# A change to a kernel

A Trainium2 kernel in raw Bass. Each change is traced through the code before it is run; then its result is given, and at the end why.

## The inputs

From the reference program:

~~~python
D_MODEL = 1024
BATCH = 1
SEQ = 512
DEPTH = 2
N_A_LAYERS = DEPTH // 2
N_B_LAYERS = DEPTH - N_A_LAYERS
NORM_EPS = 1e-6
RWKV_HEAD = 64
RWKV_HEADS = D_MODEL // RWKV_HEAD
DECAY_LORA = max(32, int(round(1.8 * (D_MODEL ** 0.5) / 32)) * 32)
AAA_LORA = max(32, int(round(1.8 * (D_MODEL ** 0.5) / 32)) * 32)
GATE_LORA = max(32, int(round(0.6 * (D_MODEL ** 0.8) / 32)) * 32)
GN_EPS = RWKV_HEAD * 1e-5
N_SHIFT_MIX = 6
DIL_PATTERNS = ((128, 1), (512, 4), (2048, 16))
N_DIL_GROUPS = len(DIL_PATTERNS)
DIL_HEADS = 8
DIL_HEAD_DIM = 64
Q_WIDTH = N_DIL_GROUPS * DIL_HEADS * DIL_HEAD_DIM
ATTN_OUT_WIDTH = DIL_HEADS * DIL_HEAD_DIM
N_EXPERT_GROUPS = 4
EXPERTS_PER_GROUP = 4
N_EXPERTS = N_EXPERT_GROUPS * EXPERTS_PER_GROUP
TOP_K_INNER = 2
EXPERT_HIDDEN = D_MODEL // 2
kernel_name = "yoco_rwkv7_dilated_hmoe"
~~~

The reference program's inputs, by name, type and shape:

~~~text
x: float32 [1, 512, 1024]
norm_mix_g: float32 [2, 1024]
norm_ffn_g: float32 [2, 1024]
rwkv_mu: float32 [1, 6, 1024]
rwkv_w_r: float32 [1, 1024, 1024]
rwkv_w_k: float32 [1, 1024, 1024]
rwkv_w_v: float32 [1, 1024, 1024]
rwkv_w0: float32 [1, 1024]
rwkv_w1: float32 [1, 1024, 64]
rwkv_w2: float32 [1, 64, 1024]
rwkv_a0: float32 [1, 1024]
rwkv_a1: float32 [1, 1024, 64]
rwkv_a2: float32 [1, 64, 1024]
rwkv_g1: float32 [1, 1024, 160]
rwkv_g2: float32 [1, 160, 1024]
rwkv_k_k: float32 [1, 1024]
rwkv_k_a: float32 [1, 1024]
rwkv_r_k: float32 [1, 16, 64]
rwkv_ln_w: float32 [1, 1024]
rwkv_ln_b: float32 [1, 1024]
rwkv_w_o: float32 [1, 1024, 1024]
kv_norm_g: float32 [1024]
w_kv: float32 [1024, 3072]
attn_w_q: float32 [1, 1024, 1536]
attn_w_o: float32 [1, 512, 1024]
moe_w_grp: float32 [2, 1024, 4]
moe_b_grp: float32 [2, 4]
moe_w_exp: float32 [2, 1024, 16]
moe_b_exp: float32 [2, 16]
moe_w_gate: float32 [2, 16, 1024, 512]
moe_w_up: float32 [2, 16, 1024, 512]
moe_w_down: float32 [2, 16, 512, 1024]
final_norm_g: float32 [1024]
~~~

## The kernel

This version passes the check below. Parts that the changes do not touch are left out, as marked.

~~~python
import concourse.bass as bass
from concourse import mybir
from contextlib import ExitStack
fp32 = mybir.dt.float32
i32 = mybir.dt.int32
fp32r = mybir.dt.float32r
ALU = mybir.AluOpType
ACT = mybir.ActivationFunctionType
AX = mybir.AxisListType
P = 128
T = 512
D = 1024
J = T // P
KT = D // P
HD = 64
H = D // HD
LORA = 64
GLORA = 160
C = 64
NC = T // C
# ... lines 21 to 27 left out
        self.eng, self.sem, self.base, self.n = eng, sem, 0, 0
    def inc(self, ins):
        ins.then_inc(self.sem, 1)
        self.n += 1
        return ins
    def wait(self):
        self.eng.wait_ge(self.sem, self.base + self.n)
# ... lines 35 to 38 left out
        self.before, self.per = self.base + self.n, per
# ... lines 40 to 56 left out
    def sb(self, name, shape, dt=fp32):
        return self.enter_context(self.nc.sbuf_tensor(self.stage + name, shape, dt))
    def ps(self, name, shape, dt=fp32):
        return self.enter_context(self.nc.psum_tensor(self.stage + name, shape, dt))
    def sem(self, name):
        self.sems.append(self.nc.alloc_semaphore(self.stage + name))
        return self.sems[-1]
def rwkv_project(nc, io, g, rw):
    with Scope(nc, "project") as s:
# ... lines 66 to 78 left out
        flat = lambda t: t[:, :, :].rearrange("p a b -> p (a b)")
# ... lines 80 to 91 left out
        bank = g["bank"]
# ... lines 93 to 132 left out
                nc.vector.scalar_tensor_tensor(out=xtemp[:, kt % 2, :], in0=xx[:, kt, :], scalar=g["par"][:, mu + kt:mu + kt + 1],
                                               in1=xT[:, kt, 1:T + 1], op0=ALU.mult, op1=ALU.add).then_inc(temp_ok, 1)
# ... lines 135 to 182 left out
        def _(pe):
            pe.wait_ge(par_in, 16 * 9)
            nc.tensor.transpose(bank[7][:, 0:P], parrow[:, :], g["ident"][:, :]).then_inc(par_tr, 1)
# ... lines 186 to 189 left out
                    ins = nc.tensor.transpose(bank[kt][:, P * j:P * j + P], xhat[:, j, P * kt:P * kt + P], g["ident"][:, :])
# ... lines 191 to 200 left out
            for i, (name, mu) in enumerate(order):
# ... lines 202 to 225 left out
                elif name in ORDER:
                    q = ORDER.index(name)
                    for half in range(2):
                        for kh in range(2):
# ... lines 230 to 233 left out
                            for m in range(4):
                                v = u + 4 * half + m
                                b = begin(v) if kh == 0 else bank[v % 8]
                                for kt in range(4):
# ... lines 238 to 242 left out
                                    last = nc.tensor.matmul(b[:, :], al, ch, start=False, stop=kh == 1 and kt == 3)
# ... lines 244 to 247 left out
                elif name in "wa":
# ... lines 249 to 252 left out
                    for kt in range(KT):
                        mix(kt)
                        last = nc.tensor.matmul(b[0:LORA, :], l1[:, kt, :], x[:, kt, :], start=kt == 0, stop=kt == KT - 1)
# ... lines 256 to 329 left out
        def _(dve):
            dve.wait_ge(par_tr, 1)
            nc.vector.tensor_copy(g["par"][:, :], bank[7][:, 0:P]).then_inc(par_ok, 1)
# ... lines 333 to 341 left out
                nc.vector.tensor_scalar(xT[:, kt, 1:T + 1], bank[kt][:, :], g["par"][:, GMIX + kt:GMIX + kt + 1], None, ALU.mult).then_inc(ev_t, 1)
# ... lines 343 to 349 left out
            def mix(name, free):
                if free:
                    dve.wait_ge(unit, free)
                at = MU + KT * dict(order)[name]
                for kt in range(KT):
                    nc.vector.scalar_tensor_tensor(out=xm[:, kt, :], in0=xx[:, kt, :], scalar=g["par"][:, at + kt:at + kt + 1],
                                                   in1=xT[:, kt, 1:T + 1], op0=ALU.mult, op1=ALU.add).then_inc(mixed, 1)
# ... lines 357 to 378 left out
def rwkv_operands(nc, io, g, rw):
    with Scope(nc, "operands") as s:
        r, k, w, a, n, e1, e2, tmp = (rw[x] for x in ["r", "k", "w", "a", "n", "e1", "e2", "tmp"])
# ... lines 382 to 386 left out
        bank = g["bank"]
        small, n_ok, sq_ok, sum_ok, root_ok, cs_ok, ex_ok = map(s.sem, ["small", "n_ok", "sq_ok", "sum_ok", "root_ok", "cs_ok", "ex_ok"])
        pool_order, sel_ok, rcp_ok, spread_ok, na_ok, nn_ok, rate_ok, k_ok, rk_ok, bonus_mm, order, exp_ok = map(s.sem, ["pool_order", "sel_ok", "rcp_ok", "spread_ok", "na_ok", "nn_ok", "rate_ok", "k_ok", "rk_ok", "bonus_mm", "dve_order", "exp_ok"])
        block = s.enter_context(nc.Block())
        @block.vector
        def _(dve):
            ch = Chain(dve, order)
            par = g["par"]
# ... lines 395 to 397 left out
            nc.vector.tensor_scalar(omk[:, :], par[:, KA_:KA_ + KT], -1.0, 1.0, ALU.mult, ALU.add).then_inc(small, 1)
            for i in range(2):
                nc.vector.tensor_scalar(hsel[:, :, i], par[:, RK_:RK_ + KT], g["blockones"][:, HD * i:HD * i + 1], None, ALU.mult).then_inc(small, 1)
            for m in range(KT):
                nc.vector.tensor_scalar(n[:, m, :], k[:, m, :], par[:, KK_ + m:KK_ + m + 1], None, ALU.mult).then_inc(n_ok, 1)
            ch.wait()
            for m in range(KT):
                nc.vector.tensor_tensor_scan(e1[:, m, :], reset[:, :], w[:, m, :], 0.0, ALU.mult, ALU.add).then_inc(cs_ok, 1)
# ... lines 406 to 408 left out
            for m in range(KT):
                dve.wait_ge(rate_ok, m + 1)
                dve.wait_ge(n_ok, m + 1)
                dve.wait_ge(sq_ok, m + 1)
                nc.vector.tensor_tensor(k[:, m, :], k[:, m, :], tmp[:, m, :], ALU.mult).then_inc(k_ok, 1)
            for m in range(KT):
                dve.wait_ge(spread_ok, m + 1)
                nc.vector.tensor_tensor(n[:, m, :], n[:, m, :], bank[m][:, :], ALU.mult).then_inc(nn_ok, 1)
            for m in range(KT):
                dve.wait_ge(k_ok, m + 1)
# ... lines 419 to 427 stand in the diff
            for m, pattern, per_partition in ((of_head[:, :, :], [[P, KT], [-HD, H]], 1), (to_head[:, :, :], [[P, KT], [1, P]], -HD)):
                ch.link(nc.gpsimd.memset(m, 1.0))
                ch.link(nc.gpsimd.affine_select(out=m, in_=m, compare_op=ALU.is_ge, fill=0.0, base=0, pattern=pattern, channel_multiplier=per_partition))
                nc.gpsimd.affine_select(out=m, in_=m, compare_op=ALU.is_ge, fill=0.0, base=HD - 1, pattern=[[-a, b] for a, b in pattern],
                                        channel_multiplier=-per_partition).then_inc(sel_ok, 1)
            for m in range(KT):
                pool.wait_ge(cs_ok, m + 1)
                nc.gpsimd.tensor_tensor(w[:, m, :], e1[:, m, :], w[:, m, :], ALU.subtract).then_inc(ex_ok, 1)
# ... lines 436 to 443 left out
        def _(act):
            par = g["par"]
            for m in range(KT):
                nc.scalar.activation(tmp[:, m, :], k[:, m, :], ACT.Square, scale=par[:, KK_ + m:KK_ + m + 1]).then_inc(sq_ok, 1)
            act.wait_ge(sum_ok, 1)
            nc.scalar.activation(norms[:, :], bank[0][0:H, :], ACT.Sqrt).then_inc(root_ok, 1)
            act.wait_ge(small, 3)
            for m in range(KT):
                nc.scalar.activation(tmp[:, m, :], a[:, m, :], ACT.Identity, scale=par[:, KA_ + m:KA_ + m + 1], bias=omk[:, m:m + 1]).then_inc(rate_ok, 1)
            act.wait_ge(ex_ok, KT)
            nc.scalar.activation(w[:, :, :], w[:, :, :], ACT.Exp, scale=DECAY).then_inc(exp_ok, 1)
            act.wait_ge(nn_ok, KT)
            nc.scalar.activation(e2[:, :, :], e1[:, :, :], ACT.Exp, scale=-DECAY).then_inc(exp_ok, 1)
            act.wait_ge(exp_ok, 2)
            nc.scalar.activation(e1[:, :, :], e1[:, :, :], ACT.Exp, scale=DECAY).then_inc(exp_ok, 1)
        @block.tensor
        def _(pe):
            pe.wait_ge(sel_ok, 2)
            for m in range(KT):
                pe.wait_ge(sq_ok, m + 1)
                last = nc.tensor.matmul(bank[0][0:H, :], of_head[:, m, :], tmp[:, m, :], start=m == 0, stop=m == KT - 1)
            last.then_inc(sum_ok, 1)
            pe.wait_ge(rcp_ok, 1)
            for m in range(KT):
                nc.tensor.matmul(bank[m][:, :], to_head[:, m, :], norms[:, :], start=True, stop=True).then_inc(spread_ok, 1)
            pe.wait_ge(small, 3)
            pe.wait_ge(nn_ok, 1)
            for m in range(KT):
                pe.wait_ge(rk_ok, m + 1)
                for j in range(J):
# ... lines 474 to 692 stand in the diff
        big = lambda x: rw[x][:, :, :].rearrange("p a b -> p (a b)").rearrange("p (j d) -> p j d", j=J)
        y, v, gate, sq, zT = big("r"), big("k"), big("w"), big("a"), rw["n"]
        ring = [rw[x][:, :, :] for x in ["e1", "e2"]]
        lnw, lnb = (rw["tmp"][:, 2 * i:2 * i + 2, :].rearrange("p a b -> p (a b)") for i in range(2))
        mu = s.sb("mu", [P, J, H])
        var = s.sb("var", [P, J, H])
        bank = g["bank"]
        v_in, g_in, lnw_in, lnb_in, bonus_ok = map(s.sem, ["v_in", "g_in", "lnw_in", "lnb_in", "bonus_ok"])
# ... lines 701 to 703 left out
        z_ok, tr, ev_a, ev_d, o_done, h_ok, pool_order = map(s.sem, ["z_ok", "tr", "ev_a", "ev_d", "o_done", "h_ok", "pool_order"])
# ... lines 705 to 708 left out
        def _(sp):
            tiles = lambda d: d.rearrange("(p j) d -> p j d", j=J)
            sp.dma_start(y, tiles(io["y_dram"])).then_inc(y_in, 16)
            sp.dma_start(v, tiles(io["v_dram"])).then_inc(v_in, 16)
            sp.dma_start(lnb, io["rwkv_ln_b"].to_broadcast([P, D])).then_inc(lnb_in, 16)
            sp.dma_start(lnw, io["rwkv_ln_w"].to_broadcast([P, D])).then_inc(lnw_in, 16)
# ... lines 715 to 719 left out
        def _(dve):
            dve.wait_ge(y_in, 16)
            ch = Chain(dve, order)
            for j in range(J):
                nc.vector.tensor_reduce(out=mu[:, j, :], in_=split(y, j), axis=AX.X, op=ALU.add).then_inc(mu_ok, 1)
# ... lines 725 to 772 left out
        def _(pe):
# ... lines 774 to 776 left out
                    ins = nc.tensor.transpose(bank[kt][:, P * j:P * j + P], y[:, j, P * kt:P * kt + P], g["ident"][:, :])
# ... lines 778 to 782 left out
            for u in range(2 * J):
                for kt in range(KT):
                    last = nc.tensor.matmul(bank[u][:, :], zT[:, kt, P * (u // 2):P * (u // 2) + P], ring[u % 2][:, kt, :], start=kt == 0, stop=kt == KT - 1)
                last.then_inc(o_done, 1)
def moe(nc, io, g, layer):
    h, bank = g["h"], g["bank"]
    NE, NG, EG = 16, 4, 4
# ... lines 790 to 872 left out
                ins = nc.tensor.transpose(bank[kt // 4][:, P * (kt % 4):P * (kt % 4) + P], xg[:, P * kt:P * kt + P], g["ident"][:, :])
# ... lines 874 to 878 left out
                ins = nc.tensor.transpose(bank[4][:, P * kt:P * kt + P], hid[:, P * kt:P * kt + P], g["ident"][:, :])
# ... lines 880 to 1184 left out
                    ins = nc.tensor.transpose(bank[kt][:, P * j:P * j + P], xn[:, j, P * kt:P * kt + P], g["ident"][:, :])
# ... lines 1186 to 1194 left out
                ins = nc.tensor.transpose(bank[1][:, (NG + NE) * j:(NG + NE) * (j + 1)], lgT[:, P * j:P * j + P], g["ident"][0:NG + NE, 0:NG + NE])
# ... lines 1196 to 1200 left out
            nc.tensor.transpose(bank[2][:, 0:NE * J], tokrow[:, :], g["ident"][0:NE * J, 0:NE * J]).then_inc(tok_tr, 1)
# ... lines 1202 to 1234 left out
def attention(nc, io, g):
    h, bank = g["h"], g["bank"]
    G, AH = 3, 8
# ... lines 1238 to 1240 left out
    with Scope(nc, "attn") as s:
# ... lines 1242 to 1247 left out
        smb, prb, pTb = (s.sb(x, [P, 2, T]) for x in ["scores", "probs", "pT"])
# ... lines 1249 to 1251 left out
        mask = [s.sb("mask0", [P, J, T]), s.sb("mask1", [P, P]), s.sb("mask2", [P, P])]
# ... lines 1253 to 1260 left out
        pool_order, mask_ok, res_mm, m2_ok, s_done, sm_ok, max_ok, p_ok, t_done, pt_ok, o_done, o_ev = map(
            s.sem, ["pool_order", "mask_ok", "res_mm", "m2_ok", "s_done", "sm_ok", "max_ok", "p_ok", "t_done", "pt_ok", "o_done", "o_ev"])
# ... lines 1263 to 1294 left out
        def split_lo(dve, n):
            dve.wait_ge(hi_ok, n + 1)
            for k in range(4):
                ins = nc.vector.scalar_tensor_tensor(out=wlo[n % 2][:, k, :], in0=raw_of(n)[:, k, :], scalar=gain(n, k) if n < NP else 1.0,
# ... lines 1299 to 1401 left out
        def _(dve):
# ... lines 1403 to 1462 left out
            for gi in range(G):
                ins = V.tensor_tensor(negm[:, gi, :, :], negm[:, gi, :, :], least[:, :, :], ALU.subtract)
# ... lines 1465 to 1496 left out
        def _(pe):
# ... lines 1498 to 1500 left out
                    ins = nc.tensor.transpose(bank[kt][:, P * j:P * j + P], xhat[:, j, P * kt:P * kt + P], g["ident"][:, :])
# ... lines 1502 to 1507 left out
            def scores(u):
                gi, hh, js = units[u]
                rows = slice(HD * (hh % 2), HD * (hh % 2) + HD)
                if u >= 2:
                    pe.wait_ge(sm_ok, u - 1)
                b = bank[4 + u % 2]
                for i, j in enumerate(js):
                    q = qT[gi][rows, hh // 2, P * j:P * j + P]
                    out, k = (b[:, :], kT[gi][rows, hh // 2, :]) if gi == 0 else (b[:, P * i:P * i + P], kT[gi][rows, hh // 2, P * j:P * j + P])
                    ins = nc.tensor.matmul(out, q, k, start=True, stop=True)
                ins.then_inc(s_done, 1)
# ... lines 1519 to 1523 left out
                    ins = nc.tensor.transpose(bank[6][:, P * i:P * i + P], pr[u % 2][:, P * i:P * i + P], g["ident"][:, :])
# ... lines 1525 to 1541 left out
            for n, (gi, kind, kh) in enumerate(pieces):
                pe.wait_ge(lo_ok, n + 1)
                for i in range(4):
# ... lines 1545 to 1551 left out
                    for k in range(4):
# ... lines 1553 to 1555 left out
                        last = three_passes(bank_of(u)[:, :], a, c, kh == 0 and k == 0, kh == 1 and k == 3)
# ... lines 1557 to 1581 left out
                    ins = nc.tensor.transpose(bank[b][:, P * j:P * j + P], oacc[0][:, j, P * b:P * b + P], g["ident"][:, :])
# ... lines 1583 to 1618 left out
def build(nc, io, out):
    top = Scope(nc, "all")
    with top:
        g = {
            "ident": top.sb("ident", [P, P]), "par": top.sb("par", [P, P]), "eps": top.sb("eps", [P, 2]),
            "blockones": top.sb("blockones", [P, P]), "chmask": top.sb("chmask", [P, P]), "upper": top.sb("upper", [P, P]), "ones": top.sb("ones", [P, P]), "h": top.sb("h", [P, J, D]),
            "ident2": top.sb("ident2", [P, C]), "down4": top.sb("down4", [P, 4]), "base16": top.sb("base16", [P, 16]), "tokid": top.sb("tokid", [P, J]), "ints": top.sb("ints", [P, 16], i32), "lowmask": top.sb("lowmask", [P, C]), "bonus": top.sb("bonus", [P, J, H]), "ss": top.sb("ss", [P, J]),
            "bank": [top.ps(f"bank{i}", [P, 512]) for i in range(8)],
# ... lines 1627 to 1633 left out
        io["y_dram"] = nc.dram_tensor("y_dram", [T, D], fp32).ap()
        io["v_dram"] = nc.dram_tensor("v_dram", [T, D], fp32).ap()
        with nc.Block() as block:
            @block.gpsimd
            def _(pool):
# ... lines 1639 to 1652 left out
                keep(g["ident"][:, :], 1.0, ALU.not_equal, 0, -1, 1)
                keep(g["upper"][:, :], 0.0, ALU.is_ge, -1, 1, -1)
                for rows, base in ((P, C), (C, 0)):
                    for x in range(2):
                        keep(g["chmask"][0:rows, C * x:C * x + C], 0.0, ALU.is_ge, base - 1 + x, 1, -1)
                for i in range(2):
                    keep(g["lowmask"][HD * i:HD * i + HD, :], 0.0, ALU.is_ge, -1, -1, 1)
                for i in range(2):
                    ch.link(nc.gpsimd.tensor_copy(g["ident2"][HD * i:HD * i + HD, :], g["ident"][HD * i:HD * i + HD, HD * i:HD * i + HD]))
                    ch.link(nc.gpsimd.memset(g["blockones"][HD * i:HD * i + HD, HD * i:HD * i + HD], 1.0))
        with Scope(nc, "rwkv") as s:
            rw = {n: s.sb("rw_" + n, [P, KT, T]) for n in "rkwa"}
# ... lines 1665 to 1671 stand in the diff
        if _STAGE >= 2:
            moe(nc, io, g, 0)
        if _STAGE >= 3:
            attention(nc, io, g)
        if _STAGE >= 4:
            moe(nc, io, g, 1)
# ... lines 1678 to 1698 left out
    arrays, io = {}, {}
# ... lines 1700 to 1702 left out
        io[name] = nc.dram_tensor(f"in_{name}_dram", a.shape, _mybir.dt.from_np(a.dtype), kind="ExternalInput").ap()
# ... lines 1704 to 1707 left out
~~~

## The check

Each version is built for the chip and then run in the instruction-level simulator with its race detector on. The run must end, and the outputs must be finite and agree with the reference within bounds. A version can fail by a data race, a semaphore race, a deadlock, NaN or inf, wrong values, a read of memory that it has not written, or a refusal by the build. The simulator fills memory that was never written with NaN and refuses most reads of bytes that still belong to an earlier tile.

## Change 1, to the kernel above

~~~diff
--- before.py
+++ after.py
@@ -419,9 +419,6 @@
                 nc.vector.tensor_tensor(tmp[:, m, :], r[:, m, :], k[:, m, :], ALU.mult).then_inc(rk_ok, 1)
             dve.wait_ge(bonus_mm, 1)
             nc.vector.tensor_copy(g["bonus"][:, :, :], bank[0][:, 0:J * H].rearrange("p (j h) -> p j h", j=J))
-            dve.wait_ge(exp_ok, 3)
-            for i in range(2):
-                nc.vector.tensor_copy(rw["pc"][:, :, KT * i:KT * i + KT].rearrange("p c m -> p m c"), e1[HD * i:HD * i + HD, :, C - 1:T:C])
         @block.gpsimd
         def _(pool):
             ch = Chain(pool, pool_order)
@@ -474,219 +471,341 @@
                     last = nc.tensor.matmul(bank[0][:, H * j + 2 * m:H * j + 2 * m + 2], tmp[:, m, j:T:J], hsel[:, m, :], start=True, stop=True)
             last.then_inc(bonus_mm, 1)
 def rwkv_chunks(nc, io, g, rw):
-    PAIRS, GP = H // 2, 4
+    GP = 4
     with Scope(nc, "chunks") as s:
         r, k, w, a, n, e1, e2, tmp = (rw[x] for x in ["r", "k", "w", "a", "n", "e1", "e2", "tmp"])
         tf = tmp[:, :, :].rearrange("p a b -> p (a b)")
-        AR, BK, BKS = (tf[:, 1024 * i:1024 * i + 1024].rearrange("p (m x t) -> p m x t", m=KT, x=2) for i in range(3))
-        first = s.sb("first", [P, H, 2 * C])
-        second = s.sb("second", [P, H, 2 * C])
-        pw = [s.sb(f"pw{i}", [P, PAIRS, 2, C]) for i in range(2)]
-        qq = s.sb("qq", [P, PAIRS, C])
-        be = s.sb("be", [P, PAIRS, 2, C])
-        sv = s.sb("sv", [P, H, HD])
-        zv = s.sb("zv", [P, H, HD])
-        decayed = s.sb("decayed", [C, H, HD])
-        ybuf = s.sb("ybuf", [P, H, HD])
+        four = [tf[:, 1024 * i:1024 * i + 1024].rearrange("p (m x t) -> p m x t", m=KT, x=2) for i in range(4)]
+        AR, BK = four[0:3], four[3]
+        hf = g["h"][:, :, :].rearrange("p a b -> p (a b)")
+        NB = [hf[:, 1536 * i:1536 * i + 1536].rearrange("p (m x t) -> p m x t", m=KT, x=3) for i in range(2)]
+        V = [hf[:, 3072 + 512 * i:3584 + 512 * i].rearrange("p (m v) -> p m v", m=KT) for i in range(2)]
+        KS = [s.sb(f"ks{i}", [P, KT, 2, C]) for i in range(2)]
+        BT = [s.sb(f"bt{i}", [P, KT, HD]) for i in range(2)]
+        KTR = [s.sb(f"kt{i}", [P, KT, HD]) for i in range(2)]
+        pw = [s.sb(f"pw{i}", [P, KT, 2, C]) for i in range(2)]
+        qa = [s.sb(f"qa{i}", [P, GP, C]) for i in range(2)]
+        qb = [[s.sb(f"qb{i}{x}", [P, GP, C]) for x in range(2)] for i in range(2)]
+        sv, zb, ub, ybuf = (s.sb(x, [P, KT, HD]) for x in ["sv", "zb", "ub", "ybuf"])
         bank = g["bank"]
-        names = ["ar_ok", "bk_ok", "bks_ok", "lh_ok", "mm_done", "n_done", "t_done", "tm_ok", "me_ok", "ne_ok", "te_ok", "q_ok", "pow_done", "q_done",
-                 "q_ev", "pow_ev", "o1_done", "z_ev", "yp_ev", "fe_done", "fe_ev_d", "fe_ev_a", "o2_done", "so_ev", "dec_ok", "v_in", "y_st"]
-        sem = {x: s.sem(x) for x in names}
-        setup = s.sem("setup")
-        heads = lambda b: slice(b, H, 2)
+        PER = {"setup": 1, "ar_ok": 2, "bk_ok": 2, "q0_ok": 3,
+               "sc0_done": 1, "sc1_done": 1, "bt_done": 1, "kt_done": 2, "zv_done": 1, "pow_done": 5, "q_done": 5,
+               "zs_done": 1, "u_done": 1, "cross_done": 1, "svp_done": 1, "su_done": 1, "rec_done": 1,
+               "nb_ok": 2, "ks_ok": 2, "n_ok": 2, "q_ok": 15, "s_ok": 2, "pw_d": 1,
+               "pw_a": 9, "z_ok": 2, "u_ok": 2, "y_ok": 2, "bt_ok": 2, "kt_ok": 2,
+               "v_in0": 64, "v_in1": 64, "y_st": 64}
+        sem = {x: s.sem(x) for x in PER}
         half = lambda b: slice(C * b, C * b + C)
         pairs = lambda gr: slice(GP * gr, GP * gr + GP)
+        cols = lambda m, width, at=0: slice(at + width * (m % GP), at + width * (m % GP) + width)
         spread = lambda t, m: t.rearrange("p (x t) -> p x t", x=1).to_broadcast([t.shape[0], m, t.shape[1]])
-        QUARTERS = [0, 2, 1, 3]
-        q_after = lambda lv, gr: 2 * (lv - 1) + gr + 1
-        pow_after = lambda lv, gr: 2 * lv + gr + 1
+        heads = [(m, b) for i in range(GP) for m in (i, GP + i) for b in range(2)]
+        side = lambda m, b: b ^ (m // GP)
+        other = lambda m, b: 1 - side(m, b)
+        at_level = lambda m, b, lv: side(m, b) ^ (m // GP & lv & 1)
+        first_of = lambda m: m % GP == 0
+        last_of = lambda m: m % GP == GP - 1
+        pw_a_after = lambda lv, gr: (2 * lv if lv else 1) + (gr if lv else 0)
+        def wait(eng, name, c, k):
+            if c * PER[name] + k > 0:
+                eng.wait_ge(sem[name], c * PER[name] + k)
+        def inc(ins, name):
+            return ins.then_inc(sem[name], 16 if name[:2] in ("v_", "y_") and name != "y_ok" else 1)
         block = s.enter_context(nc.Block())
-        def waiter(eng, c):
-            def wait(name, per, k):
-                if c * per + k:
-                    eng.wait_ge(sem[name], c * per + k)
-            return wait
         @block.sync
         def _(sp):
-            for c in range(NC):
-                wait = waiter(sp, c)
-                wait("o2_done", 2, 0)
-                src = io["v_dram"][slice(c * C, c * C + C), :]
-                sp.dma_start(sv[C:P, :, :].rearrange("p h v -> p (h v)"), src).then_inc(sem["v_in"], 16)
-                sp.dma_start(zv[C:P, :, :].rearrange("p h v -> p (h v)"), src).then_inc(sem["v_in"], 16)
-                wait("so_ev", 4, 4)
-                sp.dma_start(io["y_dram"][slice(c * C, c * C + C), :], ybuf[C:P, :, :].rearrange("p h v -> p (h v)")).then_inc(sem["y_st"], 16)
-            sp.wait_ge(sem["y_st"], 16 * NC)
+            def tokens(d, c, gr, b):
+                return d[C * c:C * c + C, :].rearrange("t (m x v) -> t m x v", x=2, v=HD)[:, pairs(gr), b, :]
+            for c in range(NC + 2):
+                if c < NC:
+                    if c >= 2:
+                        wait(sp, "rec_done", c - 2, 1)
+                    for lanes in range(2):
+                        for gr in range(2):
+                            inc(sp.dma_start(V[c % 2][half(lanes), pairs(gr), :], tokens(io["v_dram"], c, gr, lanes ^ gr ^ 1)), f"v_in{c % 2}")
+                if c >= 2:
+                    wait(sp, "y_ok", c - 2, 2)
+                    for lanes in range(2):
+                        for gr in range(2):
+                            inc(sp.dma_start(tokens(io["y_dram"], c - 2, gr, lanes ^ gr), ybuf[half(lanes), pairs(gr), :]), "y_st")
+            wait(sp, "y_st", NC, 0)
         @block.gpsimd
         def _(pool):
-            nc.gpsimd.memset(sv[0:C, :, :], 0.0).then_inc(setup, 1)
-            pool.wait_ge(setup, 1)
-            nc.gpsimd.memset(second[C:P, :, C:2 * C], 0.0).then_inc(setup, 1)
-            pool.wait_ge(setup, 2)
+            inc(nc.gpsimd.memset(sv[:, :, :], 0.0), "setup")
             for c in range(NC):
-                wait = waiter(pool, c)
-                wait("t_done", 2, 0)
-                wait("n_done", 1, 0)
                 at = slice(c * C, c * C + C)
-                nc.gpsimd.tensor_tensor(BK[:, :, 0, :], a[:, :, at], e2[:, :, at], ALU.mult).then_inc(sem["bk_ok"], 1)
-                nc.gpsimd.tensor_tensor(BK[:, :, 1, :], k[:, :, at], e2[:, :, at], ALU.mult).then_inc(sem["bk_ok"], 1)
-                last_decay = e1[:, :, c * C + (C - 1):c * C + C].to_broadcast([P, KT, C])
-                for i in range(2):
-                    wait("bk_ok", 2, i + 1)
-                    nc.gpsimd.tensor_tensor(BKS[:, :, i, :], BK[:, :, i, :], last_decay, ALU.mult).then_inc(sem["bks_ok"], 1)
-                wait("lh_ok", 2, 0)
-                nc.gpsimd.tensor_tensor(AR[:, :, 0, :], n[:, :, at], w[:, :, at], ALU.mult).then_inc(sem["ar_ok"], 1)
-                nc.gpsimd.tensor_tensor(AR[:, :, 1, :], r[:, :, at], e1[:, :, at], ALU.mult).then_inc(sem["ar_ok"], 1)
-                wait("ar_ok", 2, 2)
-                wait("o1_done", 2, 0)
-                for i in range(2):
-                    nc.gpsimd.tensor_copy(first[0:C, 8 * i:8 * i + 8, :], AR[half(i), :, :, :].rearrange("p m x t -> p m (x t)")).then_inc(sem["lh_ok"], 1)
-                    wait("lh_ok", 2, i + 1)
-                wait("so_ev", 4, 0)
-                for i in range(2):
-                    nc.gpsimd.tensor_tensor(decayed[:, i::2, :], sv[0:C, i::2, :],
-                                            rw["pc"][:, c:c + 1, KT * i:KT * i + KT].rearrange("p a (m x) -> p (a m) x", x=1).to_broadcast([C, KT, HD]),
-                                            ALU.mult).then_inc(sem["dec_ok"], 1)
-                    wait("dec_ok", 2, i + 1)
-                wait("ne_ok", 1, 1)
-                for gr in range(2):
-                    nc.gpsimd.tensor_tensor(qq[:, pairs(gr), :], pw[0][:, pairs(gr), 0, :], spread(g["ident2"][:, :], GP), ALU.add).then_inc(sem["q_ok"], 1)
+                wait(pool, "q0_ok", c, 0)
+                if c >= 3:
+                    wait(pool, "rec_done", c - 3, 1)
+                inc(nc.gpsimd.tensor_tensor(AR[c % 3][:, :, 0, :], n[:, :, at], w[:, :, at], ALU.mult), "ar_ok")
+                inc(nc.gpsimd.tensor_tensor(AR[c % 3][:, :, 1, :], r[:, :, at], e1[:, :, at], ALU.mult), "ar_ok")
+                if c >= 1:
+                    wait(pool, "kt_done", c - 1, 2)
+                inc(nc.gpsimd.tensor_tensor(BK[:, :, 0, :], a[:, :, at], e2[:, :, at], ALU.mult), "bk_ok")
+                inc(nc.gpsimd.tensor_tensor(BK[:, :, 1, :], k[:, :, at], e2[:, :, at], ALU.mult), "bk_ok")
+                if c >= 2:
+                    wait(pool, "u_done", c - 2, 1)
+                wait(pool, "nb_ok", c, 1)
+                inc(nc.gpsimd.tensor_tensor(qa[c % 2][:, :, :], NB[c % 2][:, pairs(0), 1, :], spread(g["ident2"][:, :], GP), ALU.add), "q0_ok")
+                wait(pool, "nb_ok", c, 2)
+                for x in range(2):
+                    wait(pool, "q0_ok", c, x + 1)
+                    inc(nc.gpsimd.tensor_tensor(qb[c % 2][1][half(1 - x), :, :], NB[c % 2][half(x), pairs(1), 1, :], spread(g["ident2"][half(x), :], GP), ALU.add), "q0_ok")
         @block.scalar
         def _(act):
-            for c in range(NC):
-                wait = waiter(act, c)
-                for b in range(2):
-                    wait("t_done", 2, b + 1)
-                    src = bank[6 + b][:, :].rearrange("p (m r k) -> p m r k", m=GP, r=2)
-                    for par in range(2):
-                        nc.scalar.activation(be[half(par), pairs(b), 0, :], src[0:C, :, par, :], ACT.Copy).then_inc(sem["te_ok"], 1)
-                        nc.scalar.activation(second[C:P, 8 * par + GP * b:8 * par + GP * b + GP, 0:C], src[C:P, :, par, :], ACT.Copy).then_inc(sem["te_ok"], 1)
-                for lv in range(5):
+            def power(c, lv, gr):
+                wait(act, "pow_done", c, lv + 1)
+                hi = 2 if lv < 4 else 1
+                src = bank[gr][:, :].rearrange("p (m x t) -> p m x t", m=GP, x=2)
+                inc(nc.scalar.activation(pw[lv % 2][:, pairs(gr), 0:hi, :], src[:, :, 0:hi, :], ACT.Copy), "pw_a")
+            def strip(dst, b, at, name):
+                inc(nc.scalar.activation(dst, bank[b][:, at:at + 256].rearrange("p (m v) -> p m v", m=GP), ACT.Copy), name)
+            def turned(c):
+                if c >= 2:
+                    wait(act, "rec_done", c - 2, 1)
+                wait(act, "kt_done", c, 1)
+                strip(KTR[c % 2][:, pairs(0), :], 4, 256, "kt_ok")
+                for gr in range(2):
+                    wait(act, "n_ok", c, gr + 1)
+                    strip(BT[c % 2][:, pairs(gr), :], gr, 256, "bt_ok")
+                wait(act, "kt_done", c, 2)
+                strip(KTR[c % 2][:, pairs(1), :], 2, 256, "kt_ok")
+            turned(0)
+            for c in range(NC + 1):
+                if c < NC:
+                    power(c, 0, 0)
+                if c >= 1:
+                    wait(act, "zs_done", c - 1, 1)
                     for gr in range(2):
-                        wait("pow_done", 10, pow_after(lv, gr))
-                        if lv == 0:
-                            wait("q_ok", 2, gr + 1)
-                        lo = 0 if lv < 4 else 1
-                        src = bank[4 + gr][:, :].rearrange("p (h x t) -> p h x t", h=GP, x=2)
-                        nc.scalar.activation(pw[(lv + 1) % 2][:, pairs(gr), lo:2, :], src[:, :, lo:2, :], ACT.Copy).then_inc(sem["pow_ev"], 1)
-                for b in range(2):
-                    wait("o1_done", 2, b + 1)
-                    nc.scalar.activation(zv[0:C, heads(b), :], bank[4 + b][0:C, :].rearrange("p (h v) -> p h v", h=8), ACT.Copy).then_inc(sem["z_ev"], 1)
-                for gr in range(2):
-                    wait("fe_done", 2, gr + 1)
-                    nc.scalar.activation(second[0:C, 8 + GP * gr:8 + GP * gr + GP, :], bank[gr][C:P, :].rearrange("p (h x) -> p h x", h=GP), ACT.Copy).then_inc(sem["fe_ev_a"], 1)
+                        strip(zb[:, pairs(gr), :], 4 + gr, 0, "z_ok")
+                if c < NC:
+                    for gr in range(2):
+                        power(c, 1, gr)
+                if c >= 1:
+                    wait(act, "u_done", c - 1, 1)
+                    for gr in range(2):
+                        strip(ub[:, pairs(gr), :], 4 + gr, 256, "u_ok")
+                if c < NC:
+                    for gr in range(2):
+                        power(c, 2, gr)
+                if c >= 1:
+                    wait(act, "rec_done", c - 1, 1)
+                    wait(act, "y_st", c - 1, 0)
+                    for gr in range(2):
+                        strip(ybuf[:, pairs(gr), :], 6 + gr, 0, "y_ok")
+                if c < NC:
+                    for lv in (3, 4):
+                        for gr in range(2):
+                            power(c, lv, gr)
+                if c < NC - 1:
+                    turned(c + 1)
         @block.vector
         def _(dve):
             mask = g["chmask"]
-            for c in range(NC):
-                wait = waiter(dve, c)
-                for i, q in enumerate(QUARTERS):
-                    wait("mm_done", 4, i + 1)
-                    b = bank[q][:, :].rearrange("p (h x) -> p h x", h=GP)
-                    nc.vector.tensor_tensor(pw[0][half(q // 2), pairs(q % 2), 1, :], b[0:C, :, 0:C], spread(mask[0:C, 0:C], GP), ALU.mult).then_inc(sem["tm_ok"], 1)
-                wait("n_done", 1, 1)
-                nc.vector.tensor_tensor(pw[0][:, :, 0, :], bank[4][:, :].rearrange("p (h t) -> p h t", h=PAIRS), spread(g["lowmask"][:, :], PAIRS), ALU.mult).then_inc(sem["ne_ok"], 1)
-                for lv in range(6):
+            def scores(c, gr, kind):
+                wait(dve, "sc1_done" if gr else "sc0_done", c, 1)
+                src = bank[4 + 2 * gr + kind][:, :].rearrange("p (m x) -> p m x", m=GP)
+                if kind == 0:
+                    inc(nc.vector.tensor_tensor(NB[c % 2][:, pairs(gr), 1:3, :].rearrange("p m x t -> p m (x t)"), src, spread(mask[:, :], GP), ALU.mult), "nb_ok")
+                else:
+                    inc(nc.vector.tensor_tensor(KS[c % 2][:, pairs(gr), :, :].rearrange("p m x t -> p m (x t)"), src, spread(mask[:, :], GP), ALU.mult), "ks_ok")
+            def lower(c):
+                wait(dve, "bt_done", c, 1)
+                for gr in range(2):
+                    inc(nc.vector.tensor_tensor(NB[c % 2][:, pairs(gr), 0, :], bank[gr][:, 0:256].rearrange("p (m t) -> p m t", m=GP), spread(g["lowmask"][:, :], GP), ALU.mult), "n_ok")
+            def inverse(c, lv, gr):
+                wait(dve, "q_done", c, lv)
+                src = bank[2 + gr][:, 0:256].rearrange("p (m t) -> p m t", m=GP)
+                if lv == 1:
+                    wait(dve, "q0_ok", c, 3 if gr else 1)
+                else:
+                    wait(dve, "q_ok", c, 3 * (lv - 1))
+                if gr == 0:
+                    inc(nc.vector.tensor_tensor(qa[c % 2][:, :, :], src, qa[c % 2][:, :, :], ALU.add), "q_ok")
+                else:
+                    for x in range(2):
+                        inc(nc.vector.tensor_tensor(qb[c % 2][(lv + 1) % 2][half(x), :, :], src[half(x), :, :], qb[c % 2][lv % 2][half(1 - x), :, :], ALU.add), "q_ok")
+            def state(c):
+                wait(dve, "rec_done", c, 1)
+                for gr in range(2):
+                    last = e1[:, pairs(gr), c * C + C - 1:c * C + C].to_broadcast([P, GP, HD])
+                    inc(nc.vector.tensor_tensor(sv[:, pairs(gr), :], bank[6 + gr][:, 256:512].rearrange("p (m v) -> p m v", m=GP), last, ALU.mult), "s_ok")
+            for gr in range(2):
+                for kind in range(2):
+                    scores(0, gr, kind)
+            lower(0)
+            for c in range(NC + 1):
+                if c < NC:
+                    wait(dve, "pow_done", c, 1)
+                    src = bank[1][:, :].rearrange("p (m x t) -> p m x t", m=GP, x=2)
+                    inc(nc.vector.tensor_copy(pw[0][:, pairs(1), :, :], src), "pw_d")
+                    for lv in (1, 2):
+                        for gr in range(2):
+                            inverse(c, lv, gr)
+                if c >= 1:
+                    state(c - 1)
+                if c < NC:
                     for gr in range(2):
-                        if lv > 0:
-                            wait("q_done", 10, q_after(lv, gr))
-                            if lv == 1:
-                                wait("q_ok", 2, gr + 1)
-                            nc.vector.tensor_tensor(qq[:, pairs(gr), :], bank[6 + gr][:, 0:GP * C].rearrange("p (h t) -> p h t", h=GP), qq[:, pairs(gr), :], ALU.add).then_inc(sem["q_ev"], 1)
-                    if lv < 4:
-                        q = QUARTERS[lv]
-                        b = bank[q][:, :].rearrange("p (h x) -> p h x", h=GP)
-                        nc.vector.tensor_tensor(be[half(q // 2), pairs(q % 2), 1, :], b[0:C, :, C:2 * C], spread(mask[0:C, C:2 * C], GP), ALU.mult).then_inc(sem["me_ok"], 1)
-                        nc.vector.tensor_tensor(first[C:P, GP * q:GP * q + GP, :], b[C:P, :, :], spread(mask[C:P, :], GP), ALU.mult).then_inc(sem["me_ok"], 1)
-                wait("y_st", 16, 0)
-                for b in range(2):
-                    wait("o1_done", 2, b + 1)
-                    nc.vector.tensor_copy(ybuf[C:P, heads(b), :], bank[4 + b][C:P, :].rearrange("p (h v) -> p h v", h=8)).then_inc(sem["yp_ev"], 1)
-                for gr in range(2):
-                    wait("fe_done", 2, gr + 1)
-                    nc.vector.tensor_copy(second[0:C, GP * gr:GP * gr + GP, :], bank[gr][0:C, :].rearrange("p (h x) -> p h x", h=GP)).then_inc(sem["fe_ev_d"], 1)
-                wait("dec_ok", 2, 2)
-                wait("yp_ev", 2, 2)
-                for b in range(2):
-                    wait("o2_done", 2, b + 1)
-                    o = bank[4 + b][:, :].rearrange("p (h v) -> p h v", h=8)
-                    nc.vector.tensor_tensor(sv[0:C, heads(b), :], o[0:C, :, :], decayed[:, heads(b), :], ALU.add).then_inc(sem["so_ev"], 1)
-                    nc.vector.tensor_tensor(ybuf[C:P, heads(b), :], o[C:P, :, :], ybuf[C:P, heads(b), :], ALU.add).then_inc(sem["so_ev"], 1)
+                        inverse(c, 3, gr)
+                    if c < NC - 1:
+                        scores(c + 1, 0, 0)
+                    for gr in range(2):
+                        inverse(c, 4, gr)
+                    if c < NC - 1:
+                        scores(c + 1, 0, 1)
+                        for kind in range(2):
+                            scores(c + 1, 1, kind)
+                    inverse(c, 5, 0)
+                    if c < NC - 1:
+                        lower(c + 1)
+                    inverse(c, 5, 1)
         @block.tensor
         def _(pe):
-            pe.wait_ge(setup, 2)
-            head = lambda place: (2 * place, 0) if place < 8 else (2 * (place - 8) + 1, 1)
-            flat = lambda t: t.rearrange("p x t -> p (x t)")
-            for c in range(NC):
-                wait = waiter(pe, c)
-                wait("bks_ok", 2, 2)
-                wait("te_ok", 8, 0)
-                for m in range(KT):
-                    ins = nc.tensor.transpose(bank[6 + m // 4][:, 128 * (m % 4):128 * (m % 4) + 128], flat(BKS[:, m, :, :]), g["ident"][:, :])
-                    if m % 4 == 3:
-                        ins.then_inc(sem["t_done"], 1)
-                wait("ar_ok", 2, 2)
-                wait("bk_ok", 2, 2)
-                wait("fe_ev_d", 2, 0)
-                wait("fe_ev_a", 2, 0)
-                for two in (QUARTERS[0:2], QUARTERS[2:4]):
-                    for i in range(GP):
-                        for q in two:
-                            h, par = head(GP * q + i)
-                            ins = nc.tensor.matmul(bank[q][:, 128 * i:128 * i + 128],
-                                                   flat(BK[half(par), h // 2, :, :]), flat(AR[half(par), h // 2, :, :]), start=True, stop=True)
-                            if i == GP - 1:
-                                ins.then_inc(sem["mm_done"], 1)
-                wait("so_ev", 4, 0)
-                for m in range(PAIRS):
-                    for b in range(2):
-                        ins = nc.tensor.matmul(bank[4][half(b), C * m:C * m + C], AR[half(b), m, 0, :], BK[half(b), m, 0, :], start=True, stop=True)
-                ins.then_inc(sem["n_done"], 1)
-                for lv in range(6):
-                    for gr in range(2):
-                        if lv == 0:
-                            wait("ne_ok", 1, 1)
-                            wait("te_ok", 8, 4 * (gr + 1))
-                            wait("tm_ok", 4, 2 * (gr + 1))
-                        else:
-                            wait("pow_ev", 10, pow_after(lv - 1, gr))
-                        now = pw[lv % 2]
-                        at = lambda i: GP * gr + i
-                        place = lambda i, x: slice(2 * C * i + C * x, 2 * C * i + C * x + C)
-                        for x in range(2) if lv < 4 else (1,) if lv == 4 else ():
-                            for i in range(GP):
-                                for b in range(2):
-                                    ins = nc.tensor.matmul(bank[4 + gr][half(b), place(i, x)], now[half(b), at(i), 1 - x, :], now[half(b), at(i), x, :], start=True, stop=True)
-                        if lv < 5:
-                            ins.then_inc(sem["pow_done"], 1)
-                        if lv > 0:
-                            wait("q_ok", 2, gr + 1) if lv == 1 else wait("q_ev", 10, q_after(lv - 1, gr))
-                            for i in range(GP):
-                                for b in range(2):
-                                    ins = nc.tensor.matmul(bank[6 + gr][half(b), C * i:C * i + C], now[half(b), at(i), 1, :], qq[half(b), at(i), :], start=True, stop=True)
-                            ins.then_inc(sem["q_done"], 1)
-                wait("lh_ok", 2, 2)
-                wait("v_in", 32, 32)
-                wait("me_ok", 8, 8)
-                for b in range(2):
-                    for i in range(8):
-                        ins = nc.tensor.matmul(bank[4 + b][:, HD * i:HD * i + HD], first[:, 8 * b + i, :], sv[:, 2 * i + b, :], start=True, stop=True)
-                    ins.then_inc(sem["o1_done"], 1)
-                wait("te_ok", 8, 8)
+            mm = nc.tensor.matmul
+            def scores(c, gr):
+                wait(pe, "ar_ok", c, 2)
+                wait(pe, "bk_ok", c, 2)
+                if c >= 2:
+                    wait(pe, "u_ok", c - 2, 2)
+                    if gr:
+                        wait(pe, "s_ok", c - 2, 2)
+                        wait(pe, "y_ok", c - 2, 2)
+                for m in range(GP * gr, GP * gr + GP):
+                    for kind in range(2):
+                        for b in range(2):
+                            lanes = other(m, b) if kind else side(m, b)
+                            ins = mm(bank[4 + 2 * gr + kind][half(lanes), cols(m, 128)], BK[half(b), m, kind, :],
+                                     AR[c % 3][half(b), m, :, :].rearrange("p x t -> p (x t)"), start=True, stop=True)
+                inc(ins, "sc1_done" if gr else "sc0_done")
+            def turned(c):
+                if c >= 1:
+                    wait(pe, "pw_a", c - 1, 9)
+                for m, b in heads:
+                    ins = mm(bank[m // GP][half(side(m, b)), cols(m, 64)], AR[c % 3][half(b), m, 0, :], BK[half(b), m, 0, :], start=True, stop=True)
+                for m, b in heads:
+                    ins = mm(bank[m // GP][half(side(m, b)), cols(m, 64, 256)], BK[half(b), m, 0, :], g["ident2"][half(b), :], start=True, stop=True)
+                inc(ins, "bt_done")
+                wait(pe, "nb_ok", c, 1)
                 for gr in range(2):
-                    wait("q_ev", 10, q_after(5, gr))
-                    for i in range(GP):
+                    if gr and c >= 1:
+                        wait(pe, "q_ok", c - 1, 13)
+                    for m in range(GP * gr, GP * gr + GP):
                         for b in range(2):
-                            ins = nc.tensor.matmul(bank[gr][half(b), 128 * i:128 * i + 128], qq[half(b), GP * gr + i, :], flat(be[half(b), GP * gr + i, :, :]),
-                                                   start=True, stop=True)
-                    ins.then_inc(sem["fe_done"], 1)
-                for b in range(2):
-                    wait("z_ev", 2, b + 1)
-                    wait("yp_ev", 2, b + 1)
-                    wait("fe_ev_a" if b else "fe_ev_d", 2, 2)
-                    for i in range(8):
-                        ins = nc.tensor.matmul(bank[4 + b][:, HD * i:HD * i + HD], second[:, 8 * b + i, :], zv[:, 2 * i + b, :], start=True, stop=True)
-                    ins.then_inc(sem["o2_done"], 1)
+                            ins = mm(bank[2 if gr else 4][half(other(m, b)), cols(m, 64, 256)], BK[half(b), m, 1, :], g["ident2"][half(b), :], start=True, stop=True)
+                    inc(ins, "kt_done")
+            def begin_state(c):
+                wait(pe, f"v_in{c % 2}", c // 2, 64)
+                wait(pe, "ks_ok", c, 2)
+                if c < NC - 1:
+                    wait(pe, "ks_ok", c + 1, 2)
+                    wait(pe, "nb_ok", c + 1, 2)
+                    wait(pe, "kt_ok", c + 1, 1)
+                if c >= 1:
+                    wait(pe, "s_ok", c - 1, 2)
+                    wait(pe, "y_ok", c - 1, 2)
+                    wait(pe, "u_ok", c - 1, 2)
+                else:
+                    wait(pe, "setup", 0, 1)
+                for m, b in heads:
+                    mm(bank[6 + m // GP][half(b), cols(m, 64, 256)], g["ident2"][half(b), :], sv[half(b), m, :], start=first_of(m), stop=False)
+                    ins = mm(bank[4 + m // GP][half(side(m, b)), cols(m, 64)], KS[c % 2][half(other(m, b)), m, 0, :], V[c % 2][half(other(m, b)), m, :],
+                             start=first_of(m), stop=False)
+                inc(ins, "zv_done")
+            def state_part(c):
+                wait(pe, "zv_done", c, 1)
+                for m, b in heads:
+                    ins = mm(bank[4 + m // GP][half(side(m, b)), cols(m, 64)], AR[c % 3][half(b), m, 0, :], sv[half(b), m, :], start=False, stop=last_of(m))
+                inc(ins, "zs_done")
+            def solve(c):
+                wait(pe, "z_ok", c, 2)
+                wait(pe, "q_ok", c, 15)
+                for m, b in heads:
+                    q = qb[c % 2][0] if m // GP else qa[c % 2]
+                    ins = mm(bank[4 + m // GP][half(side(m, b)), cols(m, 64, 256)], q[half(side(m, b)), m % GP, :], zb[half(side(m, b)), m, :], start=True, stop=True)
+                    mm(bank[6 + m // GP][half(side(m, b)), cols(m, 64)], KS[c % 2][half(other(m, b)), m, 1, :], V[c % 2][half(other(m, b)), m, :], start=False, stop=False)
+                inc(ins, "u_done")
+                wait(pe, "kt_ok", c, 2)
+                for m, b in heads:
+                    if m // GP == 0:
+                        mm(bank[6][half(b), cols(m, 64, 256)], KTR[c % 2][half(other(m, b)), m, :], V[c % 2][half(other(m, b)), m, :], start=False, stop=False)
+                    else:
+                        ins = mm(bank[7][half(side(m, b)), cols(m, 64)], AR[c % 3][half(b), m, 1, :], sv[half(b), m, :], start=False, stop=False)
+                inc(ins, "cross_done")
+            def finish_chunk(c):
+                wait(pe, "cross_done", c, 1)
+                for m, b in heads:
+                    if m // GP == 1:
+                        ins = mm(bank[7][half(b), cols(m, 64, 256)], KTR[c % 2][half(other(m, b)), m, :], V[c % 2][half(other(m, b)), m, :], start=False, stop=False)
+                inc(ins, "svp_done")
+                for m, b in heads:
+                    if m // GP == 0:
+                        mm(bank[6][half(side(m, b)), cols(m, 64)], AR[c % 3][half(b), m, 1, :], sv[half(b), m, :], start=False, stop=False)
+                wait(pe, "u_ok", c, 2)
+                wait(pe, "bt_ok", c, 2)
+                wait(pe, "svp_done", c, 1)
+                for m, b in heads:
+                    ins = mm(bank[6 + m // GP][half(b), cols(m, 64, 256)], BT[c % 2][half(side(m, b)), m, :], ub[half(side(m, b)), m, :], start=False, stop=False)
+                inc(ins, "su_done")
+                for gr in range(2):
+                    if gr:
+                        wait(pe, "su_done", c, 1)
+                    for m in range(GP * gr, GP * gr + GP):
+                        for b in range(2):
+                            ins = mm(bank[6 + gr][half(side(m, b)), cols(m, 64)], NB[c % 2][half(side(m, b)), m, 2, :], ub[half(side(m, b)), m, :], start=False, stop=last_of(m))
+                inc(ins, "rec_done")
+            def power(c, lv):
+                if lv == 0:
+                    wait(pe, "n_ok", c, 2)
+                    wait(pe, "nb_ok", c, 2)
+                    wait(pe, "bt_ok", c, 2)
+                else:
+                    wait(pe, "pw_a", c, pw_a_after(lv - 1, 1))
+                    wait(pe, "pw_d", c, 1)
+                now = NB[c % 2] if lv == 0 else pw[(lv - 1) % 2]
+                if lv < 5:
+                    for x in range(2 if lv < 4 else 1):
+                        for m, b in heads:
+                            rows, out = half(at_level(m, b, lv)), half(at_level(m, b, lv + 1))
+                            ins = mm(bank[m // GP][out, cols(m, 128)][:, 64 * x:64 * x + 64], now[rows, m, 1 - x, :], now[rows, m, x, :], start=True, stop=True)
+                    inc(ins, "pow_done")
+                if lv > 0:
+                    if lv == 1:
+                        wait(pe, "q0_ok", c, 3)
+                        wait(pe, "kt_ok", c, 2)
+                    else:
+                        wait(pe, "q_ok", c, 3 * (lv - 1))
+                    for m, b in heads:
+                        rows, out = half(at_level(m, b, lv)), half(at_level(m, b, lv + 1))
+                        q = qb[c % 2][lv % 2] if m // GP else qa[c % 2]
+                        ins = mm(bank[2 + m // GP][out, cols(m, 64)], now[rows, m, 0, :], q[rows, m % GP, :], start=True, stop=True)
+                    inc(ins, "q_done")
+            for gr in range(2):
+                scores(0, gr)
+            turned(0)
+            for c in range(NC + 1):
+                if c < NC:
+                    power(c, 0)
+                if c >= 1:
+                    state_part(c - 1)
+                if c < NC:
+                    power(c, 1)
+                if c >= 1:
+                    solve(c - 1)
+                if c < NC:
+                    power(c, 2)
+                if c >= 1:
+                    finish_chunk(c - 1)
+                if c < NC:
+                    power(c, 3)
+                    if c < NC - 1:
+                        scores(c + 1, 0)
+                    power(c, 4)
+                    if c < NC - 1:
+                        scores(c + 1, 1)
+                    power(c, 5)
+                    if c < NC - 1:
+                        turned(c + 1)
+                    begin_state(c)
 def rwkv_finish(nc, io, g, rw):
     h = g["h"]
     with Scope(nc, "finish") as s:
@@ -1665,7 +1784,6 @@
             rwkv_project(nc, io, g, rw)
             for x in ["n", "e1", "e2", "tmp"]:
                 rw[x] = s.sb("rw_" + x, [P, KT, T])
-            rw["pc"] = s.sb("rw_pc", [C, NC, H])
             rwkv_operands(nc, io, g, rw)
             rwkv_chunks(nc, io, g, rw)
             rwkv_finish(nc, io, g, rw)
~~~

### Trace

1. The hunks in order.
 - Operands: drops the `exp_ok, 3` wait and the two `rw["pc"]` copies.
 - `rwkv_chunks`: new buffers `AR` (3 slots) and `BK` in `tmp`; `NB` and `V` in `g["h"]`; new `KS`, `BT`, `KTR`, `pw`, `qa`, `qb`, `sv`, `zb`, `ub`, `ybuf`; a new semaphore table `PER`; all five engines rewritten.
 - Banks: 0/1 powers, N, BT; 2/3 inverse, with KT of group 1 in bank 2; 4/5 z and u, with KT of group 0 in bank 4; 6/7 y and state; 4 to 7 also hold scores.
 - Build: the `rw["pc"]` allocation goes.

2. `pc`: its printed reader (`decayed`) is gone too. The chunk stage now reads `e1` in `state`. The removed `exp_ok, 3` wait guarded only that copy inside the printed operands stage; the next stage opens after the Block.

3. Space. Old: `first`, `second` 16 KiB, `pw` 8, `qq` 2, `be` 4, `sv`, `zv`, `decayed`, `ybuf` 16, total 46 KiB. New: `KS` 8, `BT` 4, `KTR` 4, `pw` 8, `qa` 2, `qb` 4, four small ones 8, total 38 KiB. Views: 2·1536 + 2·512 = 4096 words of `h`, and 4·1024 = 4096 words of `tmp`. Both fit exactly.

4. Is `h` live across this stage? `hf` overwrites all of it. `rwkv_finish` takes `h = g["h"]`, but the lines that load or add into it are left out, as are the project's loads. This stays open as a wrong-value risk.

5. Lane layout. `side(m,b)=b^(m//GP)`. V lane L, group gr, holds head bit `lanes ^ gr ^ 1`, which is `other(m,b)=L`. The y store uses `lanes ^ gr`, matching `side`. Scores kind 0 land at side and kind 1 at other. Every printed matmul pairs equal row halves: `KS`/`V` at other, `q`/`zb` at side, `AR`/`sv` at b, `BT`/`ub` at side.

6. Algebra. `chmask` is strict for x=0 and inclusive for x=1 on both halves. `NB` slot 0 is N and slot 1 its transpose. Power level 0 yields N² and its transpose. The q update is q + (N²)ᵀq, starting at I+Nᵀ, so as lhsT it gives the inverse. Level 4 makes only x=0 and ACT copies `0:hi` with hi=1. Level 5 uses N³² from `pw[0]`.

7. Flips. Group 1 alternates halves. `qb[..][1][half(1 - x)]` receives `NB[half(x)]`, the level 1 place. `inverse` reads `qb[lv % 2][half(1-x)]` and writes `qb[(lv+1)%2][half(x)]`; level 5 ends in `qb[0]` at side, where `solve` reads. DVE has one SBUF input there, and the Pool operation's two inputs both start at `half(x)`.

8. Counts. `pw_a`: one at level 0, two at levels 1 to 4, total 9; `pw_a_after(0,1)`=1, `(1,1)`=3, `(4,1)`=9. `q_ok`: 3·5=15, and 13 marks bank 2's last inverse read, which guards KT in bank 2. `q0_ok` is 1+2=3. `v_in`: four DMAs make 64, alternating semaphores; chunk c+2 is issued only after `rec_done(c)`, after PE's wait for c. ACT's `y_st` (c−1)·64 precedes chunk c−1's stores, so later increments cannot fill it.

9. PSUM groups. In `begin_state` the first start per bank and half occurs at m=0 or m=4; all others are start=False. Per the Trainium skill's PSUM page, start clears the bits over the bank for the written quadrants, so y columns written later overwrite first and then add. No start touches banks 6/7 before `rec_done`. `solve` uses start=True in banks 4/5 only after `z_ok` 2, when z is already evacuated.

10. Row tiles into one bank half. `state_part` waits `zv_done`. KTR for group 1 comes from other rows than the AR matmuls and waits `cross_done`. The u update of bank 7 waits `svp_done`, and its final y waits `su_done`. Each switch of row half has a wait.

11. Does `power(c+1,1)` overwrite bank 3 before `inverse(c,5,1)` reads it? `solve(c)` waits `q_ok` 15 only later. But power 1 waits `pw_d` of c+1, a DVE instruction placed after that inverse in its FIFO. Bank 2 waits `kt_ok` 2.

12. Slot reuse. `scores(c+1)` follows `finish_chunk(c-1)` on PE, so `NB` and `KS` are free. BT/KTR wait `rec_done` c−2. BK waits `kt_done` 2, AR `rec_done` c−3, `qa`/`qb` `u_done` c−2. `scores(c+1,·)` waits `u_ok` of c−1, and `scores(c+1,1)` also `s_ok` and `y_ok` of c−1. `sv` is rewritten only after `rec_done`, and `begin_state` waits `s_ok`; chunk 0 uses `setup`.

13. Deadlock, middle trip. Power levels 0 to 2 need only chunk c's `n_ok`, `q0_ok` and `q_ok`. `solve(c-1)` needs `q_ok` 15, incremented before DVE's `pw_d`. `finish_chunk` releases `state` and y. `scores(c+1,0)` follows power 3, where DVE expects it. `lower(c+1)` sits after the thirteenth `q_ok`, while `bt_done` needs `pw_a` 9 and `nb_ok` 1. `begin_state(c)` needs `kt_ok(c+1,1)`, given by ACT after its powers. At c=8, PE runs only state part, solve and finish; SP drains y through trip 9. No cycle appears.

14. ACT against DVE on one bank. BT strips wait `n_ok`, so they follow `lower`. Level 0 copies split banks 0 and 1. But after `rec_done`, `state` reads columns 256:512 of banks 6/7 on all partitions, while ACT's `strip(ybuf..., 6 + gr, 0, "y_ok")` reads columns 0:256 of the same banks. Neither waits for the other. Both are reads of disjoint bytes, so no data order is missing. The Trainium skill's PSUM page nevertheless says two different engines reading one bank and quadrant together raise `PSUM_COLLISION` on the chip. The check is a simulator with a race detector, and the printed lines do not show whether it judges pairs of reads. This is the strongest suspicion and is not closed by a line.

15. Weighing. Write-involved pairs, counts, lanes, algebra and accumulation bits all close. Two doubts remain: the read/read overlap on banks 6/7, possible as a bank conflict, and the liveness of `h`, hidden. The riskiest new write-involved access, `scores(c+1,1)` into banks 6/7, is closed by `wait(pe, "s_ok", c - 2, 2)` and its `y_ok` twin. The forecast leans to a pass, with a bank conflict as the nearest alternative.

Verdict before the run: it passes the check (chance of passing: 60 in 100).

### Result

The version failed with a data race.

~~~text
PsumBankConflict: PSUM bank conflict (core 0): Activation READ(all_bank6) and the earlier DVE READ(all_bank6) both use PSUM bank 6, partitions 0-31, and nothing orders them: the earlier instruction is DVE instruction #197 and engine Activation is only synchronized with DVE instructions through #193.
Prior Instruction I-2216 : DVE TensorTensor wait:S[chunks_rec_done]>=1 out=[dt.float32@chunks_sv_set:[[512, 128], [1, 256]]] in=[dt.float32@all_bank6_set+256:[[512, 128], [1, 256]], dt.float32@rwkv_rw_e1_set+63:[[4096, 128], [512, 4], [0, 64]]] op=AluOpType.mult  update:S[chunks_s_ok]++1
Current Instruction I-1896 : ACT Activation wait:S[chunks_rec_done]>=1 out=[dt.float32@chunks_ybuf_set:[[512, 128], [1, 256]]] in=[dt.float32@all_bank6_set:[[512, 128], [1, 256]], 0, 1, 0] func=ActivationFunctionType.Copy  update:S[chunks_y_ok]++1
~~~

## Trying a fix

Step 14 found it: DVE I-2216, the `state(0)` read of bank 6 from word 256, and ACT I-1896, the `ybuf` strip of its first 256 words, both wait only `rec_done` >= 1. The strip must also wait for that group's `s_ok`.

~~~diff
--- before.py
+++ after.py
@@ -593,4 +593,5 @@
                     wait(act, "y_st", c - 1, 0)
                     for gr in range(2):
+                        wait(act, "s_ok", c - 1, gr + 1)
                         strip(ybuf[:, pairs(gr), :], 6 + gr, 0, "y_ok")
                 if c < NC:
~~~

`s_ok` rises once per group, so count gr + 1 orders the strip of bank 6 + gr after DVE's read of it. `state(c-1)` needs `rec_done` and `inverse(c,2,...)`, whose ACT copies precede the strip, so no cycle forms; trip 8 runs `state(7)`. Banks 0 to 5 show no like pair. The remaining doubt is whether hidden lines need `h`, or a numeric slip the first fault hid. Chance of passing: 84 in 100.

The patched version passed the check.

The run confirms that ordering each pair of reads clears the conflict, and that no deadlock, count slip or wrong value lay behind it; the patched version was not run on a chip. The patch cures the fault at both banks. It gives up the overlap of `state` with the `ybuf` strip of the same bank, and holds ACT's level 3 and 4 copies behind that wait. ACT's own `rec_done` wait is now redundant.

## Why change 1 failed

The deciding rule is that two engines may not access one PSUM bank and quadrant at the same time, reads included and even at disjoint columns, so a wait must order them. It comes from the checker's message and from the Trainium skill's PSUM page, which measured such a ScalarE and VectorE pair raising `PSUM_COLLISION`, mostly with wrong read data. On a chip the error and the wrong data are a risk whenever the two reads overlap in time.

The trace in hindsight. Step 14 found the exact pair and said "Neither waits for the other", then discounted it because "the printed lines do not show whether it judges pairs of reads". The check's text lists a data race and does not name a PSUM bank conflict, so that remark was true, but the page it cited includes read against read. An unordered pair that the page calls a hardware error should have turned the forecast towards a failure; step 15 instead called it only "possible as a bank conflict" and leaned to a pass.

The removed code gave a further clue. There ACT read `bank[4 + b][0:C, :]` while DVE read `bank[4 + b][C:P, :]`, and the `fe_done` copies split `bank[gr]` at `C` the same way: partitions 0-63 against 64-127, different quadrants. The new lane layout makes both reads span all 128 partitions, and that separation is lost.

The other doubt, step 4's liveness of `h`, is unchanged in the patched version. Its pass shows no wrong value from it in the simulator. Steps 3, 5 and 8 hold on a recount. Step 13 misstates two waits, though no deadlock follows. Power levels 0 to 2 do not need only `n_ok`, `q0_ok` and `q_ok`: they also wait for `nb_ok`, `bt_ok`, `pw_a`, `pw_d` and `kt_ok`. And in PE's `turned` no wait for `nb_ok` 1 precedes `bt_done`: the line `inc(ins, "bt_done")` stands before `wait(pe, "nb_ok", c, 1)`, which holds back `kt_done`.

To carry over. When a rewrite lets two engines use one PSUM bank, as ACT and DVE do here after the same PE semaphore, check that waits order the two accesses, reads included, or that they stay in different 32-partition quadrants; disjoint columns do not separate them.
